# A change to a kernel

A Trainium2 kernel in Tile. Each change is traced through the code before it is run; then its result is given, and at the end why.

## The inputs

From the reference program:

~~~python
D_MODEL = 1024
BATCH = 1
SEQ = 256
DEPTH = 1
HEAD_DIM = 64
FOX_HEADS = 8
NSA_HEADS = 8
NSA_KV_GROUPS = 2
NSA_HPG = NSA_HEADS // NSA_KV_GROUPS
FOX_WIDTH = FOX_HEADS * HEAD_DIM
NSA_WIDTH = NSA_HEADS * HEAD_DIM
NSA_KV_WIDTH = NSA_KV_GROUPS * HEAD_DIM
CMP_BLOCK = 32
CMP_STRIDE = 16
SEL_BLOCK = 64
SEL_TOPN = 16
WINDOW = 512
FOX_Q_BLOCK = 128
NSA_Q_BLOCK = 64
REL_BUCKETS = 32
REL_MAX_DIST = 128
N_EXPERTS = 32
TOP_K = 4
D_EXPERT = D_MODEL
SWIGLU_LIMIT = 7.0
SWIGLU_ALPHA = 1.702
MOE_BLOCK = 256
RMS_EPS = 1e-6
NEG = -1e30
BIG = 1e9
IN_SIZES = (FOX_WIDTH, FOX_WIDTH, FOX_WIDTH, FOX_HEADS, NSA_WIDTH,
            NSA_KV_WIDTH, NSA_KV_WIDTH, NSA_KV_WIDTH, NSA_KV_WIDTH, NSA_KV_WIDTH, NSA_KV_WIDTH,
            3 * NSA_HEADS, D_MODEL, D_MODEL)
IN_WIDTH = sum(IN_SIZES)
kernel_name = "hybrid_fox_nsa_moe_block"
_drawn_inputs = setup_inputs
def setup_inputs(seed: int = 0) -> dict:
    key = jax.random.key(seed)
    ks = jax.random.split(key, 32)
    f32 = jnp.float32
    L, D, E, F = DEPTH, D_MODEL, N_EXPERTS, D_EXPERT
    def nrm(k, shape, s):
        return jax.random.normal(k, shape, f32) * s
    return {
        "x": nrm(ks[0], (BATCH, SEQ, D), 1.0),
        "c": nrm(ks[1], (BATCH, D), 1.0),
        "w_ada": nrm(ks[2], (L, D, 6 * D), 0.5 * D ** -0.5),
        "b_ada": nrm(ks[3], (L, 6 * D), 0.02),
        "g_mix_pre": 1.0 + nrm(ks[4], (L, D), 0.05),
        "g_mix_post": 1.0 + nrm(ks[5], (L, D), 0.05),
        "w_in": nrm(ks[6], (L, D, IN_WIDTH), D ** -0.5),
        "b_forget": jax.random.uniform(ks[7], (L, FOX_HEADS), f32, 3.0, 6.0),
        "pe_k": nrm(ks[8], (L, CMP_BLOCK, HEAD_DIM), 0.5),
        "pe_v": nrm(ks[9], (L, CMP_BLOCK, HEAD_DIM), 0.5),
        "w_cmp_k": nrm(ks[10], (L, CMP_BLOCK * HEAD_DIM, HEAD_DIM), (CMP_BLOCK * HEAD_DIM) ** -0.5),
        "w_cmp_v": nrm(ks[11], (L, CMP_BLOCK * HEAD_DIM, HEAD_DIM), (CMP_BLOCK * HEAD_DIM) ** -0.5),
        "w_fox_proj": nrm(ks[12], (L, FOX_WIDTH, D), FOX_WIDTH ** -0.5),
        "w_nsa_proj": nrm(ks[13], (L, NSA_WIDTH, D), NSA_WIDTH ** -0.5),
        "w_mix_out": nrm(ks[14], (L, D, D), D ** -0.5),
        "rel_bias": nrm(ks[15], (REL_BUCKETS, NSA_HEADS), 0.5),
        "g_ffn_pre": 1.0 + nrm(ks[16], (L, D), 0.05),
        "g_ffn_post": 1.0 + nrm(ks[17], (L, D), 0.05),
        "w_router": nrm(ks[18], (L, D, E), D ** -0.5),
        "b_router": nrm(ks[19], (L, E), 0.01),
        "w_gate": nrm(ks[20], (L, E, D, F), D ** -0.5),
        "b_gate": nrm(ks[21], (L, E, F), 0.01),
        "w_up": nrm(ks[22], (L, E, D, F), D ** -0.5),
        "b_up": nrm(ks[23], (L, E, F), 0.01),
        "w_down": nrm(ks[24], (L, E, F, D), F ** -0.5),
        "b_down": nrm(ks[25], (L, E, D), 0.01),
    }
def setup_inputs(seed=0):
    import zlib
    import numpy as np
    out = dict(_drawn_inputs(seed))
    spreads = {}
    factors = {'pe_k': 8.0,
     'g_ffn_post': 4.176,
     'b_router': 3.065,
     'b_gate': 8.0,
     'b_up': 8.0,
     'b_down': 8.0}
    for name, (base, spread) in spreads.items():
        noise = np.random.default_rng([zlib.crc32(name.encode()), seed]).standard_normal(out[name].shape)
        drawn = base * np.exp(spread * noise) if base else spread * noise
        out[name] = __import__('jax').numpy.asarray(drawn.astype(out[name].dtype))
    for name, factor in factors.items():
        out[name] = (out[name] * factor).astype(out[name].dtype)
    return out
~~~

## The kernel

This version passes the check below. Parts that the changes do not touch are left out, as marked.

~~~python
import math
from contextlib import ExitStack
import numpy as np
import concourse.bass as bass
import concourse.tile as tile
from concourse import mybir
from concourse._compat import with_exitstack
F32 = mybir.dt.float32
F32R = mybir.dt.float32r
BF = mybir.dt.bfloat16
I32 = mybir.dt.int32
U32 = mybir.dt.uint32
AF = mybir.ActivationFunctionType
OP = mybir.AluOpType
AX = mybir.AxisListType
ET = mybir.EngineType
S, D = 256, 1024
KT = D // 128
NE, TOPK = 32, 4
NBUCKET, MAXDIST = 32, 128
# ... lines 21 to 28 stand in the diff
def shape_constants():
    c = np.zeros((128, C_NP), np.float32)
    f = np.zeros((128, C_NF), np.float32)
    p = np.arange(128)
    c[:, C_ID:C_ID + 128] = np.eye(128)
    f[:, C_U:C_U + 128] = p[:, None] <= p[None, :]
    f[:, C_CM + 128:C_CM + 256] = np.where(p[None, :] <= p[:, None], 0.0, NEG)
    c[:, C_IOTA:C_IOTA + 128] = p[None, :] + 1
    f[:, C_BD:C_BD + 8] = (p[:, None] // 16) == np.arange(8)[None, :]
# ... lines 38 to 47 stand in the diff
    b = np.zeros((32, 768), np.float32)
    dist = 255 - np.arange(384)
    n = np.maximum(dist, 0)
    large = 16 + (np.log(np.maximum(n, 1).astype(np.float32) / np.float32(16.0))
                  / np.float32(math.log(MAXDIST / 16)) * np.float32(16.0)).astype(np.int32)
    bucket = np.where(n < 16, n, np.minimum(large, NBUCKET - 1))
    ok = dist >= 0
    b[bucket[ok], np.arange(384)[ok]] = 1.0
    b[:8, 384:] = np.where(ok, 0.0, NEG)[None, :]
    return np.concatenate([c, f], 1), b
@with_exitstack
def block_kernel(ctx: ExitStack, tc: tile.TileContext, consts_d, buck_d, params_d, relb_d, x_d, xT_d, wada_d, win1_d, win2_d, win3_d,
                 wc_d, wfox_d, wnsa_d, wmix_d, wr_d, bias_d, wg_d, wu_d, wd_d, out_d):
    nc = tc.nc
    PS = bass.MemoryType.PSUM
    pers = ctx.enter_context(tc.tile_pool(name="pers", bufs=1, side="left"))
    pz = ctx.enter_context(tc.tile_pool(name="two", bufs=1, side="left"))
    A_BUFS, B_BUFS, C_BUFS, SPLITS = 7, 5, 3, 3
    poolA = ctx.enter_context(tc.tile_pool(name="strA", bufs=A_BUFS, side="left"))
    ring = [(poolA, "wa")] * A_BUFS
    ring_pos = [0]
    def stream(src, cut=False):
        pool, tag = ring[ring_pos[0] % len(ring)]
        ring_pos[0] += 1
        t = pool.tile([128, 2048], F32, name=tag, tag=tag, **({"bufs": SPLITS} if tag == "sp" else {}))
        n, cols = src.shape[1], src.shape[2]
        v = t[:, :n * cols].rearrange("p (a b) -> p a b", a=n)
        if cut:
            nc.sync.dma_start(v[:, :n // 2, :], src[:, :n // 2, :])
            nc.sync.dma_start(v[:, n // 2:, :], src[:, n // 2:, :])
        else:
            nc.sync.dma_start(v, src)
        return v
    def tile_of(src, n):
        return src.rearrange("p (n c) -> p n c", n=n)
    frA = ctx.enter_context(ExitStack())
    fa = frA.enter_context(tc.tile_pool(name="frA", bufs=1, side="right"))
# ... lines 85 to 87 left out
    fb = frB.enter_context(tc.tile_pool(name="frB", bufs=1, side="right"))
# ... lines 89 to 92 left out
    cst = pers.tile([128, C_NP], F32, name="cst")
    nc.sync.dma_start(cst, consts_d[:, :C_NP])
    xt = pers.tile([128, 2, D], F32, name="xt")
    nc.sync.dma_start(xt, x_d.rearrange("(i p) d -> p i d", p=128))
    ident = cst[:, C_ID:C_ID + 128]
    iota1 = cst[:, C_IOTA:C_IOTA + 128]
# ... lines 99 to 132 left out
        for _ in range(3):
# ... lines 134 to 137 left out
        nc.scalar.activation(scr, src, AF.Square, accum_out=ss)
# ... lines 139 to 145 left out
        ps = ps_pj("cbp")
# ... lines 147 to 151 left out
    ss = pers.tile([128, 2, 2], F32, name="xss")
    for i in range(2):
        for h in range(2):
            square_sum(xt[:, i, h * 512:(h + 1) * 512], xn[i][:, h * 512:(h + 1) * 512], ss[:, i, h:h + 1])
    rx = [rsqrt(ss[:, i], f"xrs{i}") for i in range(2)]
    for i in range(2):
        nc.scalar.mul(xn[i], xt[:, i, :], rx[i])
    pb = ps_t("bps")
    nc.tensor.matmul(pb[:8, :384], relb, buck[:, :384], start=True, stop=True)
    rrev = fb.tile([8, 384], F32, name="rrev", tag="p0", bufs=2)
    nc.vector.tensor_tensor(rrev, pb[:8, :384], buck[:8, 384:], op=OP.add)
    scr = tc.dram_tile([8, 384], F32, name="scr")
    nc.scalar.dma_start(scr, rrev)
    adaT = pers.tile([128, 48], F32, name="adaT")
    def ada(v, qs=range(4)):
        for q in qs:
            for r in range(2):
                n = 8 * v + 2 * q + r
                w = ada_w[v, q][:, r, :]
                nc.vector.tensor_tensor_reduce(out=w, in0=w, in1=cb_, scale=1.0,
                                               scalar=par[:, P_BADA + n:P_BADA + n + 1], op0=OP.mult, op1=OP.add,
                                               accum_out=adaT[:, n:n + 1])
    SH1, SC1, GA1, SH2, SC2, GA2 = (adaT[:, 8 * i:8 * i + 8] for i in range(6))
    a1 = pers.tile([128, KT], F32, name="a1")
    BLK = ["fk", "fq", "fv", "mf0", "mf1", "mn0", "mn1"]
    blk_w = {}
    def load_blk(i):
        blk_w[BLK[i]] = [stream(tile_of(win3_d[2 * i + h], 4)) for h in range(2)]
    nc.sync.dma_start(cstF, consts_d[:, C_NP:])
# ... lines 181 to 188 stand in the diff
    hlo = pz.tile([128, KT, S], F32R, name="hlo", tag="hzl")
    def split(w, n, cols):
        t = pz.tile([128, 2, 1024], F32R, name="wsp", tag="sp", bufs=SPLITS)
        hi, lo = t[:, 0, :], t[:, 1, :]
        hv = hi[:, :n * cols].rearrange("p (a b) -> p a b", a=n)
        lv = lo[:, :n * cols].rearrange("p (a b) -> p a b", a=n)
        nc.scalar.copy(hv, w)
        nc.vector.tensor_tensor(lv, w, hv.bitcast(F32), op=OP.subtract)
        return hv, lv
    def mm_T(ps, q, hv, lv):
        for k2 in range(2):
            kt = 2 * q + k2
            for ct in range(4):
                o = ps[ct // 2][:, (ct % 2) * 256:(ct % 2 + 1) * 256]
                c = slice(ct * 128, (ct + 1) * 128)
                nc.tensor.matmul(o, hv[:, k2, c], hhi[:, kt, :], start=(kt == 0 and ct % 2 == 0), stop=False,
                                 skip_group_check=True)
                nc.tensor.matmul(o, hv[:, k2, c], hlo[:, kt, :], start=False, stop=False, skip_group_check=True)
                nc.tensor.matmul(o, lv[:, k2, c], hhi[:, kt, :], start=False, stop=(kt == KT - 1),
                                 skip_group_check=True)
    def mm_N(ps, q, hv, lv):
        cols = hv.shape[2]
        for k2 in range(2):
            kt = 2 * q + k2
            for i in range(2):
                t = slice(i * 128, (i + 1) * 128)
                nc.tensor.matmul(ps[i][:, :cols], hhi[:, kt, t], hv[:, k2, :], start=(kt == 0), stop=False)
                nc.tensor.matmul(ps[i][:, :cols], hlo[:, kt, t], hv[:, k2, :], start=False, stop=False)
                nc.tensor.matmul(ps[i][:, :cols], hhi[:, kt, t], lv[:, k2, :], start=False, stop=(kt == KT - 1))
# ... lines 218 to 220 left out
        ps = [ps_pj("pjT") for _ in range(2)]
# ... lines 222 to 226 left out
        ps = [ps_pj("pjN") for _ in range(2)]
# ... lines 228 to 233 left out
    for q in range(4):
# ... lines 235 to 244 left out
        for k2 in range(2):
            kt = 2 * q + k2
            src = pt[:, k2 * 256:(k2 + 1) * 256]
# ... lines 248 to 273 left out
    nc.scalar.activation(lf, lf, AF.Exp, scale=-1.0)
    gts = fb.tile([128, 2, 24], F32, name="gts")
    nc.scalar.activation(gts, zg, AF.Exp, scale=-1.0)
# ... lines 277 to 306 left out
    def ev_cmp(b, ps):
        if b == 0:
            for a, (dst, off) in enumerate(((xpk, P_PEK), (xpv, P_PEV))):
                for par_ in range(2):
                    for g in range(2):
                        src = ps[64 * g:64 * g + 64, a, :]
# ... lines 313 to 341 left out
        def f(b, ps):
            nc.scalar.mul(dst[:, 2 * b:2 * b + 2, :], ps, 0.125)
        return f
    def ev_copy(dst):
        def f(b, ps):
            nc.vector.tensor_copy(dst[:, 2 * b:2 * b + 2, :], ps)
# ... lines 348 to 369 left out
    nc.vector.tensor_reduce(mc, lc, axis=AX.X, op=OP.max)
    nc.vector.tensor_tensor(lc, lc, mc[:, :, None].to_broadcast([128, 16, 16]), op=OP.subtract)
    nc.scalar.activation(lc, lc, AF.Exp)
    nc.vector.tensor_reduce(mc, lc, axis=AX.X, op=OP.add)
# ... lines 374 to 415 left out
    def attend(L, v, ops, first, last):
# ... lines 417 to 420 left out
        p0 = fb.tile([128, 2, 256], F32, name="p0", tag="p0", bufs=2)
# ... lines 422 to 427 left out
        for g in range(2):
            nc.tensor.matmul(ops[64 * g:64 * g + 64, 0:256], v(g, 0), p0[:, g, :], start=first, stop=False,
                             skip_group_check=True)
        for g in range(2):
            nc.tensor.matmul(ops[64 * g:64 * g + 64, 128:256], v(g, 1), p1[:, g, :], start=False, stop=last,
                             skip_group_check=True)
# ... lines 434 to 436 left out
    def nsa_pair(j):
        ops = ps_o("nO")
        nc.tensor.matmul(ops[:, :S], vbd[:, 2 * j:2 * j + 2, :].rearrange("p g d -> p (g d)"), pcT, start=True, stop=False,
                         skip_group_check=True)
# ... lines 441 to 447 left out
    def fox_pair(j):
        def decay(sps):
            for g in range(2):
                h = 2 * j + g
                for i, o, n in ((1, 0, 256), (0, 256, 128)):
                    nc.tensor.matmul(sps[:, g, o:o + n], hsn[:, h:h + 1].to_broadcast([128, 128]), XC[:, 0:n],
                                     start=False, stop=False, skip_group_check=True)
                    nc.tensor.matmul(sps[:, g, o:o + n], XC[:, i * 128:(i + 1) * 128],
                                     hs[:, h:h + 1].to_broadcast([128, n]), start=False, stop=True,
                                     skip_group_check=True)
# ... lines 458 to 465 left out
        def f(b, ps):
            (nc.scalar.copy if b else nc.vector.tensor_copy)(mg[:, 4 * c + 2 * b:4 * c + 2 * b + 2, :], ps)
# ... lines 468 to 492 left out
    poolB = ctx.enter_context(tc.tile_pool(name="strB", bufs=B_BUFS, side="left", reuse_waits="tile"))
# ... lines 494 to 517 left out
    for half in range(2):
        for br, ws in (("f", w_fox), ("n", w_nsa)):
            ps = ps_s("oP")
            for a in range(2):
                hv, lv = split(ws[a][:, :, half * 512:(half + 1) * 512], 2, 512)
                for k2 in range(2):
                    j = 2 * a + k2
                    for ct in range(4):
                        o = ps[:, ct // 2, (ct % 2) * 256:(ct % 2 + 1) * 256]
                        c = slice(ct * 128, (ct + 1) * 128)
                        nc.tensor.matmul(o, hv[:, k2, c], y_hi[br][:, j, :], start=(j == 0 and ct % 2 == 0), stop=False,
                                         skip_group_check=True)
                        nc.tensor.matmul(o, hv[:, k2, c], y_lo[br][:, j, :], start=False, stop=False,
                                         skip_group_check=True)
                        nc.tensor.matmul(o, lv[:, k2, c], y_hi[br][:, j, :], start=False, stop=(j == 3),
                                         skip_group_check=True)
            for b in range(2):
                n0 = 4 * half + 2 * b
                src = ps[:, b, :].rearrange("p (a t) -> p a t", a=2)
# ... lines 537 to 558 left out
    def route(src, h, i, buf, acc):
# ... lines 560 to 563 left out
        for g in range(4):
            nc.tensor.matmul(acc[32 * g:32 * g + 32, i * 128:(i + 1) * 128], wr2[:, 4 * h + g, :],
                             buf[:, g * 128:(g + 1) * 128], start=(h == 0 and i == 0), stop=(h == 1),
                             skip_group_check=True, tile_position=(0, 32 * g))
# ... lines 568 to 586 left out
    poolC = ctx.enter_context(tc.tile_pool(name="strC", bufs=C_BUFS, side="left", reuse_waits="tile"))
    frE = ctx.enter_context(ExitStack())
    fe = frE.enter_context(tc.tile_pool(name="frE", bufs=1, side="right", reuse_waits="tile"))
# ... lines 590 to 593 left out
    for h in range(2):
        parts = {}
        for a, i in [(0, 0), (0, 1), (1, 0), (1, 1), (2, 0), (3, 0), (2, 1), (3, 1)]:
# ... lines 597 to 599 left out
            with ExitStack() as order:
                if (a, i) == (2, 1):
                    order.enter_context(tc.issue_after(last.ins))
                for k2 in range(2):
# ... lines 604 to 607 left out
                    last = nc.tensor.matmul(mx[i][:, h, :], zhi[:, kt, t], lv[:, k2, :], start=False,
                                            stop=(kt == KT - 1))
        for i in range(2):
            square_sum(mx[i][:, h, :], ps_o("sq"), ss[:, i, h:h + 1])
            nc.vector.tensor_tensor(mgs[h][:, i, :], mx[i][:, h, :], G1[:, h * 512:(h + 1) * 512], op=OP.mult)
        for i in range(2):
            route(mgs[h][:, i, :], h, i, fe.tile([128, 512], F32, name="mTc", tag="mTc", bufs=2), prm)
    r1 = [rsqrt(ss[:, i], f"mrs{i}") for i in range(2)]
    prl = gather_groups(prm, fe, "rMp")
    ss2 = pers.tile([128, 2, 2], F32, name="yss")
    for i in range(2):
        for b in range(2):
            c = slice(b * 512, (b + 1) * 512)
            nc.vector.scalar_tensor_tensor(xt[:, i, c], mgs[b][:, i, :], r1[i], xt[:, i, c], op0=OP.mult, op1=OP.add)
            square_sum(xt[:, i, c], ps_pj("sq"), ss2[:, i, b:b + 1])
    for i in range(2):
        nc.vector.scalar_tensor_tensor(xlg[:, i, :], prl[:, i * 32:i * 32 + 32], r1[i], xlg[:, i, :], op0=OP.mult,
                                       op1=OP.add)
    r2 = [rsqrt(ss2[:, i], f"yrs{i}") for i in range(2)]
    lg = pers.tile([128, 2, 32], F32, name="lg")
    for i in range(2):
        nc.vector.scalar_tensor_tensor(lg[:, i, :], xlg[:, i, :], r2[i], rcb, op0=OP.mult, op1=OP.add)
    v8 = pers.tile([128, 2, 8], F32, name="v8")
    i8 = pers.tile([128, 2, 8], U32, name="i8")
    for i in range(2):
        nc.vector.max(v8[:, i, :], lg[:, i, :])
# ... lines 634 to 640 stand in the diff
        nc.vector.tensor_tensor(oh[:, i], cst[:, C_IOTA:C_IOTA + 32][:, :, None].to_broadcast([128, 32, 4]),
# ... lines 642 to 648 stand in the diff
    nc.tensor.matmul(pq[:, 0:32], ub[:, 0, :], Mb[:, 0, :], start=True, stop=True)
    nc.tensor.matmul(pq[:, 32:64], ub[:, 1, :], Mb[:, 0, :], start=True, stop=False)
    nc.tensor.matmul(pq[:, 32:64], ub[:, 0, :], Mb[:, 1, :], start=False, stop=True)
    nc.tensor.matmul(pq[:, 64:96], ub[:, 1, :], Mb[:, 0, :], start=True, stop=False)
    nc.tensor.matmul(pq[:, 64:96], ub[:, 1, :], Mb[:, 1, :], start=False, stop=True)
    pos = pers.tile([128, 2, 32], F32, name="pos")
    nc.vector.tensor_tensor(pos, pq[:, :64].rearrange("p (i e) -> p i e", i=2), M, op=OP.mult)
    cnt = pers.tile([1, 32], I32, name="cnt")
    nc.vector.tensor_copy(cnt, pq[0:1, 64:96])
    cmaxf = pers.tile([1, 1], F32, name="cmaxf")
    nc.vector.tensor_reduce(cmaxf, pq[0:1, 64:96], axis=AX.X, op=OP.max)
    cmax = pers.tile([1, 1], I32, name="cmax")
# ... lines 661 to 664 left out
    ring[:] = ([(poolB, "wb")] * 3 + [(poolA, "wa")] * 5 + [(poolC, "wc")] * C_BUFS + [(poolA, "wa")] * 2
               + [(poolB, "wb")] * 2 + [(pz, "sp")] * SPLITS)
    ring_pos[0] = 0
    mo = ctx.enter_context(tc.tile_pool(name="moe", bufs=1, side="right", reuse_waits="tile"))
    pm = ctx.enter_context(tc.tile_pool(name="psM", bufs=1, space=PS))
    res = {}
    def new_yacc():
        res["y"] = pz.tile([128, 2, D], F32, name="yacc", tag="hzh")
        nc.gpsimd.memset(res["y"], 0.0)
    def ps_w(name="pw"):
        return pm.tile([128, 512], F32, name=name, tag="pw", bufs=4)
    def ps_x(name="px"):
        return pm.tile([128, 512], F32, name=name, tag="px", bufs=2)
# ... lines 678 to 693 stand in the diff
                else:
                    dve = nc.vector.tensor_scalar(xg[:, kt, :], src, a2[:, kt:kt + 1], SH2[:, kt:kt + 1], op0=OP.mult,
                                                  op1=OP.add)
        return pe, act_, dve
    def glu(gps, act):
        n = act.shape[1]
        nc.vector.tensor_scalar(act, gps, LIMIT, None, op0=OP.min)
        sgm = mo.tile([128, 512], F32, name="sgm", tag="sgm")[:, :n]
        nc.scalar.activation(sgm, act, AF.Sigmoid, scale=ALPHA)
        nc.vector.tensor_tensor(act, act, sgm, op=OP.mult)
    def lift(ups, act):
        nc.vector.tensor_scalar(ups, ups, -LIMIT, LIMIT, op0=OP.max, op1=OP.min)
        nc.vector.scalar_tensor_tensor(act, ups, 1.0, act, op0=OP.add, op1=OP.mult)
    def weigh(dps, wsl, hi, lo):
        nc.scalar.activation(hi, dps, AF.Copy, scale=wsl)
        nc.vector.scalar_tensor_tensor(lo, dps, wsl, hi.bitcast(F32), op0=OP.mult, op1=OP.subtract)
    def add_slots(ps, ys, st, i, h, start, stop):
        for n in range(2):
            nc.tensor.matmul(ps, st[:, i * 128:(i + 1) * 128], ys[n][:, h * 512:(h + 1) * 512],
                             start=(start and n == 0), stop=(stop and n == 1))
    def combine(ys, st):
        for i in range(2):
            for h in range(2):
                cps = ps_c("cc")
# ... lines 718 to 781 stand in the diff
        return [stream(rows_src(w[e], 2 * a, 2), cut=w is wd_d and e == NE - 1 and a == 3) for a in range(4)]
    first = [stream(rows_src(wg_d[0], 2 * a, 2)) for a in (2, 3)]
    ahead = {}
    for w, e in ((wu_d, 0), (wg_d, 1), (wu_d, 1), (wd_d, 0)):
        ahead[w.name, e] = load_w(w, e)
    two = []
    for a, tag in enumerate(("hzh", "hzl")):
        t = pz.tile([128, 2, D], F32, name="w" + tag, tag=tag)
# ... lines 790 to 889 stand in the diff
        with tc.If(nc.values_load(cmax, min_val=0, max_val=S) > 128, preferred_fallthrough_block=False):
# ... lines 891 to 904 stand in the diff
    nc.scalar.activation(s4, e4, AF.Sigmoid, scale=-1.0)
    nc.scalar.activation(e4, e4, AF.Sigmoid)
    nc.vector.reciprocal(s4, s4)
    nc.vector.tensor_tensor(e4, e4, s4, op=OP.mult)
    den = pers.tile([128, 2], F32, name="den")
# ... lines 910 to 934 stand in the diff
            load_ada(5, (q,))
            ada(5, (q,))
# ... lines 937 to 943 stand in the diff
                    nc.tensor.transpose(pt[:, k * 128:(k + 1) * 128],
# ... lines 945 to 973 stand in the diff
            nc.vector.tensor_tensor(yg[i][:, c], total[i, h], G2[:, c], op=OP.mult)
    r = [rsqrt(ss[:, i], f"ors{i}") for i in range(2)]
    for i in range(2):
        for h in range(2):
            c = slice(h * 512, (h + 1) * 512)
            nc.vector.scalar_tensor_tensor(xt[:, i, c], yg[i][:, c], r[i], xt[:, i, c], op0=OP.mult, op1=OP.add)
            nc.sync.dma_start(out_d[i * 128:(i + 1) * 128, c], xt[:, i, c])
def kernel(**inputs):
    import concourse.bacc as _bacc
    from concourse.bass_utils import run_bass_kernel_spmd as _run
    a = {k: np.asarray(v) for k, v in inputs.items()}
    f = lambda n: np.ascontiguousarray(a[n][0])
    col = lambda v: np.ascontiguousarray(v.reshape(-1, 128).T)
    rep = lambda v: np.broadcast_to(v.reshape(1, -1), (128, v.size))
    def pe(v):
        w = v.reshape(16, 2, 64).transpose(2, 1, 0).reshape(64, 32)
        return np.concatenate([w, w], 0)
    c, b = shape_constants()
    params = np.concatenate([col(a["c"][0]), col(a["b_ada"][0]), col(a["g_mix_pre"][0]), col(a["g_mix_post"][0]),
                             col(a["g_ffn_pre"][0]), col(a["g_ffn_post"][0]), pe(a["pe_k"][0]), pe(a["pe_v"][0]),
# ... lines 994 to 998 left out
    nq = cut("nq", 512).reshape(D, 2, 4, 64).transpose(0, 2, 1, 3).reshape(D, 512)
    w_in = np.concatenate([cut("vsl", 128), cut("vwn", 128), cut("ff", 8), cut("ng", 24),
# ... lines 1001 to 1003 left out
    def tiles(v, k, cols):
        v = v.reshape(*v.shape[:-2], v.shape[-2] // (128 * k), k, 128, v.shape[-1] // cols, cols)
        v = np.moveaxis(v, (-5, -2, -3, -4, -1), (-5, -4, -3, -2, -1))
        return v.reshape(*v.shape[:-2], k * cols)
    w_ada = tiles(a["w_ada"][0].T, 2, D)[:, 0]
    w_in3 = tiles(w_in[:, 1312:], 4, 512).transpose(1, 0, 2, 3).reshape(14, 128, 2048)
    experts = lambda n: tiles(a[n][0], 2, D)[:, :, 0]
    mats = lambda v: tiles(v, 2, D)[:, 0]
    arrays = {
        "consts": c, "bucket_consts": b, "params": params, "rel_bias": a["rel_bias"],
        "x": a["x"][0], "xT": tiles(a["x"][0].T, KT, S)[0, 0], "w_ada": w_ada,
        "w_in1": tiles(w_in[:, :800], 2, 800)[:, 0], "w_in2": tiles(w_in[:, 800:1312], 2, 512)[:, 0], "w_in3": w_in3, "w_cmp": np.concatenate([cmpw("w_cmp_k"), cmpw("w_cmp_v")], 1),
        "w_fox_proj": mats(a["w_fox_proj"][0]),
# ... lines 1017 to 1023 stand in the diff
    feed, args = {}, []
    for n, v in arrays.items():
        v = np.ascontiguousarray(v)
        feed[f"in_{n}_dram"] = v
        args.append(nc.dram_tensor(f"in_{n}_dram", v.shape, mybir.dt.from_np(v.dtype), kind="ExternalInput").ap())
    args.append(nc.dram_tensor("out_0_dram", (S, D), F32, kind="ExternalOutput").ap())
    with tile.TileContext(nc) as tc:
        block_kernel(tc, *args)
    r = _run(nc, [feed], core_ids=[0])
    return r.results[0]["out_0_dram"].reshape(1, S, D)
~~~

## The check

Each version is built for the chip and then run in the instruction-level simulator with its race detector on. The run must end, and the outputs must be finite and agree with the reference within bounds. A version can fail by a data race, a semaphore race, a deadlock, NaN or inf, wrong values, a read of memory that it has not written, or a refusal by the build. The simulator fills memory that was never written with NaN and refuses most reads of bytes that still belong to an earlier tile. Tile gives a tile its slot at its first write; tiles of one tag take their slots in the order in which the code first writes them, while other ready work may be reordered; a deadlock over slots is found when the kernel is built. The race detector takes semaphore waits and drains, with what follows from them, as order. Queue order serves between TensorE's matmuls and transposes, except in the row-tile case below; on another engine it does not order a compute instruction's write after an earlier compute instruction's read, whatever the distance. It also counts as data races, when nothing orders them, two engines on one PSUM bank and 32-partition quadrant, reads included; two matmuls from different row tiles of one tiling mode into one bank and quadrant; and two Pool instructions in which different Q7 cores both read or both write the same 16 partitions, the cores being counted from each operand's start partition. A wait on an engine's compute instruction covers its earlier compute instructions. Most reads of SBUF or PSUM bytes last written under another tensor's name are refused, padding included.

## Change 1, to the kernel above

~~~diff
--- before.py
+++ after.py
@@ -21,8 +21,8 @@
 NEG = -1e30
 EPS = 1e-6
 LIMIT, ALPHA = 7.0, 1.702
-CH = 64
-C_ID, C_IOTA, C_SLOT, C_ES, C_QM, C_NP = 0, 128, 256, 259, 291, 297
+SL = 32
+C_ID, C_IOTA, C_SLOT, C_ES, C_NP = 0, 128, 256, 259, 291
 C_U, C_CM, C_BD, C_RV, C_HS, C_FL, C_NF = 0, 128, 384, 392, 394, 402, 530
 P_C, P_BADA, P_GPRE, P_GPOST, P_GFPRE, P_GFPOST, P_PEK, P_PEV, P_BF, P_BR, P_N = (
     0, 8, 56, 64, 72, 80, 88, 120, 152, 160, 192)
@@ -38,10 +38,8 @@
     f[:, C_RV] = p >= 31
     f[:, C_RV + 1] = 1.0
     c[:, C_SLOT] = p % 32 + 1
-    c[:, C_SLOT + 1] = p % 64 + 1
+    c[:, C_SLOT + 1] = np.where(p < 128 - SL, p + SL + 1, -1)
     c[:, C_SLOT + 2] = p + 1
-    c[:, C_QM:C_QM + 4] = (p[:, None] // 32) == np.arange(4)[None, :]
-    c[:, C_QM + 4:C_QM + 6] = (p[:, None] // 64) == np.arange(2)[None, :]
     f[:, C_HS:C_HS + 8] = ((p[:, None] % 32) == np.arange(8)[None, :]) & (p[:, None] < 96)
     c[:, C_ES:C_ES + 32] = (p[:, None] % 32) == np.arange(32)[None, :]
     f[:, C_FL:C_FL + 128] = np.eye(128)[::-1]
@@ -181,8 +179,17 @@
     btr = stream(bass.AP(tensor=scr.tensor, offset=scr.offset, ap=[[1, 128], [384, 8], [1, 256]]))
     wc = stream(wc_d.rearrange("p (r d) -> p r d", r=32))
     wck, wcv = wc[:, 0:16, :], wc[:, 16:32, :]
-    biasf = pers.tile([96, D], F32, name="biasf")
-    nc.sync.dma_start(biasf, bias_d)
+    bb = pers.tile([96, 3, D], BF, name="bb")
+    es3 = pers.tile([96, 32], BF, name="es3")
+    nc.gpsimd.tensor_copy(es3, cst[:96, C_ES:C_ES + 32])
+    bsrc = [stream(tile_of(bias_d[:, 0:2 * D], 2)), stream(tile_of(bias_d[:, 2 * D:], 1))]
+    for m in range(3):
+        bs = bsrc[m // 2][:96, m % 2, :]
+        nc.gpsimd.tensor_copy(bb[:, m, :], bs)
+        for g in (1, 2, 2):
+            r = slice(32 * g, 32 * g + 32)
+            nc.gpsimd.tensor_tensor(bs[r, :], bs[r, :], bb[r, m, :], op=OP.subtract)
+            nc.gpsimd.tensor_copy(bb[r, m, :], bs[r, :])
     wr = fa.tile([128, KT, 32], F32, name="wr")
     nc.sync.dma_start(wr, wr_d.rearrange("p (k e) -> p k e", k=KT))
     hhi = pz.tile([128, KT, S], F32R, name="hhi", tag="hzh")
@@ -634,7 +641,7 @@
         nc.vector.max_index(i8[:, i, :], v8[:, i, :], lg[:, i, :])
     f8 = pers.tile([128, 2, 8], F32, name="f8")
     nc.vector.tensor_scalar(f8, i8, 1.0, None, op0=OP.add)
-    oh = fa.tile([128, 2, 32, 4], F32, name="oh")
+    oh = fe.tile([128, 2, 32, 4], F32, name="oh")
     M = pers.tile([128, 2, 32], F32, name="M")
     Mb = pers.tile([128, 2, 32], BF, name="Mb")
     for i in range(2):
@@ -642,7 +649,7 @@
                                 f8[:, i, None, 0:4].to_broadcast([128, 32, 4]), op=OP.is_equal)
     nc.vector.tensor_reduce(M, oh, axis=AX.X, op=OP.add)
     nc.vector.tensor_copy(Mb, M)
-    ub = fa.tile([128, 2, 128], BF, name="ub")
+    ub = fe.tile([128, 2, 128], BF, name="ub")
     nc.vector.tensor_copy(ub[:, 0, :], ucum)
     nc.vector.tensor_copy(ub[:, 1, :], ones)
     pq = ps_t("pq")
@@ -678,16 +685,17 @@
     def ps_c(name="pcc"):
         return pm.tile([128, 512], F32, name=name, tag="pcc", bufs=2)
     def gather(ohs, xg):
+        n = ohs.shape[2]
         for b in range(2):
             ps = ps_x("gx")
             for k in range(4):
                 kt = 4 * b + k
                 for i in range(2):
-                    pe = nc.tensor.matmul(ps[:, k * 128:(k + 1) * 128], xt[:, i, kt * 128:(kt + 1) * 128], ohs[:, i],
+                    pe = nc.tensor.matmul(ps[:, k * n:(k + 1) * n], xt[:, i, kt * 128:(kt + 1) * 128], ohs[:, i],
                                           start=(i == 0), stop=(i == 1))
             for k in range(4):
                 kt = 4 * b + k
-                src = ps[:, k * 128:(k + 1) * 128]
+                src = ps[:, k * n:(k + 1) * n]
                 if k % 2:
                     act_ = nc.scalar.activation(xg[:, kt, :], src, AF.Identity, bias=SH2[:, kt:kt + 1],
                                                 scale=a2[:, kt:kt + 1])
@@ -718,64 +726,57 @@
                 add_slots(cps, ys, st, i, h, True, True)
                 dst = res["y"][:, i, h * 512:(h + 1) * 512]
                 nc.vector.tensor_tensor(dst, cps, dst, op=OP.add)
-    def slot_rows(e, st, shift, col):
+    def slots(st, e, n, col, shift):
         pb_ = ps_x("pb")
-        nc.tensor.matmul(pb_[:, :S], esel[:, e:e + 1].to_broadcast([32, 128]), posT, start=True, stop=True)
-        nc.vector.tensor_scalar(st, pb_[:, :S], -float(shift), cst[:, C_SLOT + col:C_SLOT + col + 1], op0=OP.add,
-                                op1=OP.is_equal)
-    def onehot(e, c, reps):
-        oh1 = mo.tile([128, 2, 128], F32, name="oh1", tag="oh1")
-        w = 128 // reps
+        k = 128 // n
+        for d in range(n):
+            nc.tensor.matmul(pb_[d * k:(d + 1) * k, :], es3[:, e + d:e + d + 1].to_broadcast([96, k]), rw, start=True,
+                             stop=True, skip_group_check=True, tile_position=(0, d * k))
+        src = pb_[:, 0:S]
+        ids = cst[:, C_SLOT + col:C_SLOT + col + 1]
+        if shift:
+            nc.vector.tensor_scalar(st, src, -float(shift), ids, op0=OP.add, op1=OP.is_equal)
+        else:
+            nc.vector.tensor_scalar(st, src, ids, None, op0=OP.is_equal)
+        wsl = mo.tile([128, 1], F32, name="wsl", tag="wsl", bufs=3)
+        wst = mo.tile([128, S], F32, name="wst", tag="sgm")
+        nc.vector.tensor_tensor_reduce(out=wst, in0=st.bitcast(F32), in1=pb_[:, S:2 * S], scale=1.0, scalar=0.0,
+                                       op0=OP.mult, op1=OP.add, accum_out=wsl)
+        return wsl
+    def onehot(oh, e, first, n):
         for i in range(2):
             src = pos[:, i, e:e + 1]
-            if c:
+            if first:
                 pc_ = mo.tile([128, 1], F32, name="posc", tag="posc", bufs=2)
-                nc.vector.tensor_scalar(pc_, src, -128.0 * c, None, op0=OP.add)
+                nc.vector.tensor_scalar(pc_, src, -float(first), None, op0=OP.add)
                 src = pc_
-            nc.vector.tensor_scalar(oh1[:, i, :].rearrange("p (a s) -> p a s", a=reps),
-                                    iota1[:, None, :w].to_broadcast([128, reps, w]), src, r2[i], op0=OP.is_equal,
-                                    op1=OP.mult)
-        return oh1
-    def slot_weights(e, c, reps):
-        oh1 = onehot(e, c, reps)
-        wsl = mo.tile([128, 4], F32, name="wsl", tag="wsl", bufs=2)
-        pw_ = ps_x("pwsl")
-        for i in range(2):
-            nc.tensor.matmul(pw_[:, 0:1], oh1[:, i], W[:, i, e:e + 1], start=(i == 0), stop=(i == 1))
-        if reps == 1:
-            nc.vector.tensor_copy(wsl[:, 0:1], pw_[:, 0:1])
-        else:
-            q = C_QM if reps == 4 else C_QM + 4
-            nc.vector.tensor_scalar(wsl[:, 0:reps], cst[:, q:q + reps], pw_[:, 0:1], None, op0=OP.mult)
-        return wsl
+            nc.vector.tensor_scalar(oh[:, i, :], iota1[:, :n], src, r2[i], op0=OP.is_equal, op1=OP.mult)
     def turn(act, aT):
         n = act.shape[1]
         pt = ps_x("aTp")
         for b in range(n // 128):
             nc.tensor.transpose(pt[:, b * 128:(b + 1) * 128], act[:, b * 128:(b + 1) * 128], ident)
         nc.scalar.copy(aT[:, 0:n], pt[:, 0:n])
-    def products(ps, e, m, lhs, w, reps):
-        M, N = 128 // reps, min(512, D // reps)
-        for r in range(reps):
-            k = slice(32 * m, 32 * m + 32)
-            nc.tensor.matmul(ps[r * M:(r + 1) * M, :N], cst[k, C_ES + e:C_ES + e + 1].to_broadcast([32, M]),
-                             biasf[k, r * N:(r + 1) * N], start=True, stop=False, skip_group_check=True,
-                             tile_position=(32 * m, r * M))
+    Q = D // 4
+    def products(ps, e, m, lhs, w):
+        for r in range(4):
+            nc.tensor.matmul(ps[r * SL:(r + 1) * SL, :Q], es3[:, e:e + 1].to_broadcast([96, SL]),
+                             bb[:, m, r * Q:(r + 1) * Q], start=True, stop=False, skip_group_check=True,
+                             tile_position=(0, r * SL))
         for kt in range(KT):
-            for r in range(reps):
-                nc.tensor.matmul(ps[r * M:(r + 1) * M, :N], lhs(kt), w[kt // 2][:, kt % 2, r * N:(r + 1) * N],
-                                 start=False, stop=(kt == KT - 1), skip_group_check=True, tile_position=(0, r * M))
+            for r in range(4):
+                nc.tensor.matmul(ps[r * SL:(r + 1) * SL, :Q], lhs(kt), w[kt // 2][:, kt % 2, r * Q:(r + 1) * Q],
+                                 start=False, stop=(kt == KT - 1), skip_group_check=True, tile_position=(0, r * SL))
     def products_128(ps, e, m, lhs, w):
-        k = slice(32 * m, 32 * m + 32)
         for h in range(2):
-            nc.tensor.matmul(ps[h], cst[k, C_ES + e:C_ES + e + 1].to_broadcast([32, 128]),
-                             biasf[k, h * 512:(h + 1) * 512], start=True, stop=False)
+            nc.tensor.matmul(ps[h], es3[:, e:e + 1].to_broadcast([96, 128]), bb[:, m, h * 512:(h + 1) * 512],
+                             start=True, stop=False)
         for kt in range(KT):
-            rows = w(kt) if callable(w) else w[kt // 2][:, kt % 2, :]
+            rows = w(kt)
             for h in range(2):
                 nc.tensor.matmul(ps[h], lhs(kt), rows[:, h * 512:(h + 1) * 512], start=False, stop=(kt == KT - 1))
     engs = [ET.PE, ET.Activation, ET.DVE]
-    xg, rv, act, ysst = {}, {}, {}, {}
+    xg, rv, act, wts = {}, {}, {}, {}
     def load_w(w, e):
         if (w.name, e) in ahead:
             return ahead.pop((w.name, e))
@@ -790,100 +791,84 @@
         nc.sync.dma_start(t, rows_src(wg_d[0], 2 * a, 2))
         two.append(t)
     ahead[wg_d.name, 0] = two + first
-    def by_count(e, few, many):
-        with tc.If(rv[e] > CH, preferred_fallthrough_block=False) as cmp:
-            many()
-        with cmp.Else():
-            with tc.If(rv[e] > 32, preferred_fallthrough_block=False) as cmp2:
-                few(2)
-            with cmp2.Else():
-                few(4)
-    def gather_pair(e):
-        o2 = mo.tile([128, 2, 2, CH], F32, name="oh2", tag="oh2")
-        for i in range(2):
-            for d in range(2):
-                nc.vector.tensor_scalar(o2[:, i, d], iota1[:, :CH], pos[:, i, e + d:e + d + 1], r2[i], op0=OP.is_equal,
-                                        op1=OP.mult)
-        x2 = mo.tile([128, KT, 2, CH], F32, name="xg2", tag="xg", bufs=2)
-        last = gather(o2.rearrange("p i d s -> p i (d s)"), x2.rearrange("p k e s -> p k (e s)"))
+    def gather4(e):
+        o4 = mo.tile([128, 2, 128], F32, name="oh1", tag="oh1")
+        for d in range(4):
+            onehot(o4[:, :, d * SL:(d + 1) * SL], e + d, 0, SL)
+        x4 = mo.tile([128, KT, 128], F32, name="xg4", tag="xg")
+        last = gather(o4, x4)
         with ExitStack() as order:
             for ins in last:
                 order.enter_context(tc.issue_after(ins.ins))
-            for d in range(2):
-                xg[e + d] = x2[:, :, d, :]
+            for d in range(4):
+                xg[e + d] = x4[:, :, d * SL:(d + 1) * SL]
                 rv[e + d] = nc.values_load(cnt[0:1, e + d:e + d + 1], engines=engs)
     def big(name):
         return mo.tile([128, D], F32, name=name, tag="big")
-    def gate_full(ps, w, e, c, x1, a):
-        gather(onehot(e, c, 1), x1)
-        products_128(ps, e, 0, lambda kt: x1[:, kt, :], w)
-        for h in range(2):
-            glu(ps[h], a[:, h * 512:(h + 1) * 512])
-    def up_full(ps, w, e, x1, a):
-        products_128(ps, e, 1, lambda kt: x1[:, kt, :], w)
-        for h in range(2):
-            lift(ps[h], a[:, h * 512:(h + 1) * 512])
-    def turn_full(a, aT):
-        for h in range(2):
-            turn(a[:, h * 512:(h + 1) * 512], aT[:, h * 512:(h + 1) * 512])
-    def down_full(dps, w, e, c, aT, ys, st):
-        products_128(dps, e, 2, lambda kt: aT[:, kt * 128:(kt + 1) * 128], w)
-        wsl = slot_weights(e, c, 1)
-        slot_rows(e, st, 128 * c, 2)
-        for h in range(2):
-            weigh(dps[h], wsl[:, 0:1], ys[0][:, h * 512:(h + 1) * 512], ys[1][:, h * 512:(h + 1) * 512])
-    def new_ps():
-        return [ps_w() for _ in range(2)]
-    def new_act():
-        return mo.tile([128, D], F32, name="act", tag="act", bufs=2)
     def new_ys():
         t = pz.tile([128, 2, D], F32R, name="ys", tag="hzl")
-        return [t[:, n, :] for n in range(2)], mo.tile([128, S], F32R, name="st", tag="st")
-    def new_x1():
-        return big("xg1").rearrange("p (k s) -> p k s", k=KT)
-    def expert_gate(e):
-        w, ps = load_w(wg_d, e), new_ps()
-        act[e], x1 = new_act(), new_x1()
-        xg[e] = xg[e], x1
-        def few(reps):
-            n = D // reps
-            products(ps[0], e, 0, lambda kt: xg[e][0][:, kt, 0:128 // reps], w, reps)
-            glu(ps[0][:, :n], act[e][:, 0:n])
-        by_count(e, few, lambda: gate_full(ps, w, e, 0, x1, act[e]))
-    def expert_up(e, before):
-        w, ps = load_w(wu_d, e), new_ps()
-        def few(reps):
-            before()
-            n = D // reps
-            products(ps[0], e, 1, lambda kt: xg[e][0][:, kt, 0:128 // reps], w, reps)
-            lift(ps[0][:, :n], act[e][:, 0:n])
-        def many():
-            before()
-            up_full(ps, w, e, xg[e][1], act[e])
-        by_count(e, few, many)
-    def expert_down(e, w):
-        ys, st = ysst[e] = new_ys()
-        aT, dps = big("aT"), new_ps()
-        def few(reps):
-            n = D // reps
-            turn(act[e][:, 0:n], aT[:, 0:n])
-            av = aT[:, 0:n].rearrange("p (b r s) -> p b r s", b=n // 128, r=reps)
-            products(dps[0], e, 2, lambda kt: av[:, kt % (n // 128), kt // (n // 128), :], w, reps)
-            wsl = slot_weights(e, 0, reps)
-            slot_rows(e, st, 0, 0 if reps == 4 else 1)
-            s = mo.tile([128, 512], F32, name="s", tag="sgm")[:, :n]
-            nc.scalar.copy(s, dps[0][:, :n])
-            for r in range(reps):
-                c = slice(r * n, (r + 1) * n)
-                weigh(s, wsl[:, r:r + 1], ys[0][:, c], ys[1][:, c])
-        def many():
-            turn_full(act[e], aT)
-            down_full(dps, w, e, 0, aT, ys, st)
-        by_count(e, few, many)
+        return [t[:, n, :] for n in range(2)]
+    def new_st():
+        return mo.tile([128, S], F32R, name="st", tag="st", bufs=2)
+    def rest(e, f):
+        with tc.If(rv[e] > SL, preferred_fallthrough_block=False):
+            f(1)
+            with tc.If(rv[e] > 2 * SL, preferred_fallthrough_block=False):
+                f(2)
+                with tc.If(rv[e] > 3 * SL, preferred_fallthrough_block=False):
+                    f(3)
+    def gate(e, x, w, a):
+        ps = ps_w()
+        products(ps, e, 0, lambda kt: x[:, kt, :], w)
+        glu(ps[:, :Q], a)
+    def up(e, x, w, a):
+        ps = ps_w()
+        products(ps, e, 1, lambda kt: x[:, kt, :], w)
+        lift(ps[:, :Q], a)
+    def down(e, a, w, y, p0):
+        aT = mo.tile([128, Q], F32, name="aT", tag="aT", bufs=2)
+        turn(a, aT)
+        av = aT.rearrange("p (b r s) -> p b r s", b=2, r=4)
+        ps = ps_w()
+        products(ps, e, 2, lambda kt: av[:, kt % 2, kt // 2, :], w)
+        for r in range(4):
+            (nc.scalar.copy if r % 2 else nc.vector.tensor_copy)(y[p0:p0 + SL, r * Q:(r + 1) * Q],
+                                                                 ps[r * SL:(r + 1) * SL, :Q])
+    def split_slots(y, wsl):
+        ys = new_ys()
+        for h in range(2):
+            c = slice(h * 512, (h + 1) * 512)
+            weigh(y[:, c], wsl, ys[0][:, c], ys[1][:, c])
+        return ys
+    def rest_front(e, wg, wu):
+        a3 = mo.tile([128, 3, Q], F32, name="act3", tag="act3")
+        xr = mo.tile([128, KT, 96], F32, name="xr", tag="big")
+        def f(c):
+            if c == 1:
+                o3 = mo.tile([128, 2, 96], F32, name="oh3", tag="oh1")
+                onehot(o3, e, SL, 96)
+                gather(o3, xr)
+            x, a = xr[:, :, (c - 1) * SL:c * SL], a3[:, c - 1, :]
+            gate(e, x, wg, a)
+            up(e, x, wu, a)
+        rest(e, f)
+        return a3
+    def rest_back(e, a3, wd):
+        with tc.If(rv[e] > SL, preferred_fallthrough_block=False):
+            y = big("y3")
+            nc.vector.memset(y, 0.0)
+            st = new_st()
+            wsl = slots(st, e, 1, 1, 0)
+            down(e, a3[:, 0, :], wd, y, 0)
+            with tc.If(rv[e] > 2 * SL, preferred_fallthrough_block=False):
+                down(e, a3[:, 1, :], wd, y, SL)
+                with tc.If(rv[e] > 3 * SL, preferred_fallthrough_block=False):
+                    down(e, a3[:, 2, :], wd, y, 2 * SL)
+            combine(split_slots(y, wsl), st)
     def overflow():
         def rows_of(w, e):
             def f(kt):
-                t = mo.tile([128, D], F32, name="wrow", tag="xg", bufs=2)
+                t = mo.tile([128, D], F32, name="wrow", tag="xg")
                 nc.sync.dma_start(t, w[e][kt // 2][:, kt % 2 * D:(kt % 2 + 1) * D])
                 return t
             return f
@@ -891,14 +876,31 @@
             for e in range(NE):
                 r_e = nc.values_load(cnt[0:1, e:e + 1], min_val=0, max_val=S)
                 with tc.If(r_e > 128, preferred_fallthrough_block=False):
-                    x1, a, aT = new_x1(), pz.tile([128, 2, D], F32, name="acto", tag="hzl")[:, 0, :], big("aT")
-                    gate_full(new_ps(), rows_of(wg_d, e), e, 1, x1, a)
-                    up_full(new_ps(), rows_of(wu_d, e), e, x1, a)
-                    turn_full(a, aT)
-                    ys, st = new_ys()
-                    down_full(new_ps(), rows_of(wd_d, e), e, 1, aT, ys, st)
+                    o1 = mo.tile([128, 2, 128], F32, name="oh1", tag="oh1")
+                    onehot(o1, e, 128, 128)
+                    x1 = big("xg1").rearrange("p (k s) -> p k s", k=KT)
+                    a = pz.tile([128, 2, D], F32, name="acto", tag="hzl")[:, 0, :]
+                    gather(o1, x1)
+                    ps = [ps_w() for _ in range(2)]
+                    products_128(ps, e, 0, lambda kt: x1[:, kt, :], rows_of(wg_d, e))
+                    for h in range(2):
+                        glu(ps[h], a[:, h * 512:(h + 1) * 512])
+                    ps = [ps_w() for _ in range(2)]
+                    products_128(ps, e, 1, lambda kt: x1[:, kt, :], rows_of(wu_d, e))
+                    for h in range(2):
+                        lift(ps[h], a[:, h * 512:(h + 1) * 512])
+                    aT = big("aT")
+                    for h in range(2):
+                        turn(a[:, h * 512:(h + 1) * 512], aT[:, h * 512:(h + 1) * 512])
+                    ps = [ps_w() for _ in range(2)]
+                    products_128(ps, e, 2, lambda kt: aT[:, kt * 128:(kt + 1) * 128], rows_of(wd_d, e))
+                    st = new_st()
+                    wsl = slots(st, e, 1, 2, 128)
+                    ys = new_ys()
+                    for h in range(2):
+                        weigh(ps[h], wsl, ys[0][:, h * 512:(h + 1) * 512], ys[1][:, h * 512:(h + 1) * 512])
                     combine(ys, st)
-    gather_pair(0)
+    gather4(0)
     e4 = pers.tile([128, 2, 4], F32, name="e4")
     s4 = pers.tile([128, 2, 4], F32, name="s4")
     nc.vector.tensor_tensor(e4, v8[:, :, 0:4], v8[:, :, 0:1].to_broadcast([128, 2, 4]), op=OP.subtract)
@@ -910,25 +912,31 @@
     nc.vector.tensor_reduce(den, e4, axis=AX.X, op=OP.add)
     nc.vector.reciprocal(den, den)
     nc.vector.tensor_tensor(e4, e4, den[:, :, None].to_broadcast([128, 2, 4]), op=OP.mult)
-    W = pers.tile([128, 2, 32], F32, name="W")
+    W = mo.tile([128, 2, 3, 32], F32, name="W", tag="act3")
     oh = mo.tile([128, 2, 32, 4], F32, name="ohW", tag="oh1")
     for i in range(2):
         nc.vector.tensor_tensor(oh[:, i], cst[:, C_IOTA:C_IOTA + 32][:, :, None].to_broadcast([128, 32, 4]),
                                 f8[:, i, None, 0:4].to_broadcast([128, 32, 4]), op=OP.is_equal)
         nc.vector.tensor_tensor(oh[:, i], oh[:, i], e4[:, i, None, :].to_broadcast([128, 32, 4]), op=OP.mult)
-    nc.vector.tensor_reduce(W, oh, axis=AX.X, op=OP.add)
-    r2i = pers.tile([128, 2], F32, name="r2i")
-    for i in range(2):
-        nc.vector.reciprocal(r2i[:, i:i + 1], r2[i])
-        nc.vector.tensor_scalar(W[:, i, :], W[:, i, :], r2i[:, i:i + 1], None, op0=OP.mult)
+    nc.vector.tensor_reduce(W[:, :, 0, :], oh, axis=AX.X, op=OP.add)
+    for g in (1, 2):
+        nc.vector.tensor_copy(W[:, :, g, :], W[:, :, 0, :])
     pqt = ps_x("pqT")
     for i in range(2):
         nc.tensor.transpose(pqt[:32, i * 128:(i + 1) * 128], pos[:, i, :], ident)
-    esel = pers.tile([32, 32], BF, name="esel")
-    nc.vector.tensor_copy(esel, cst[:32, C_ES:C_ES + 32])
-    posT = pers.tile([32, S], BF, name="posT")
-    nc.vector.tensor_copy(posT, pqt[:32, :S])
+        nc.tensor.transpose(pqt[:96, S + i * 128:S + (i + 1) * 128], W[:, i, :, :].rearrange("p g e -> p (g e)"), ident)
+    rw = mo.tile([96, 2 * S], BF, name="rw")
+    nc.gpsimd.memset(rw, 0.0)
+    nc.vector.tensor_copy(rw[:32, 0:S], pqt[:32, 0:S])
+    wT = mo.tile([96, S], F32, name="wT", tag="sgm")
+    nc.vector.tensor_copy(wT, pqt[:96, S:2 * S])
+    nc.vector.tensor_copy(rw[:, S:2 * S], wT)
+    for g in (1, 2, 2):
+        r = slice(32 * g, 32 * g + 32)
+        nc.vector.tensor_tensor(wT[r, :], wT[r, :], rw[r, S:2 * S], op=OP.subtract)
+        nc.vector.tensor_copy(rw[r, S:2 * S], wT[r, :])
     gp2 = pers.tile([128, KT], F32, name="gp2")
+    done, wu = None, {}
     for e in range(NE + 1):
         if NE - 10 < e < NE - 1 and e % 2 == 0:
             q = (e - NE + 8) // 2
@@ -937,7 +945,7 @@
         if e == NE - 1:
             nc.vector.tensor_tensor(gp2, GA2, par[:, P_GFPOST:P_GFPOST + 8], op=OP.mult)
         if e == NE:
-            G2 = mo.tile([128, D], F32, name="G2", tag="act", bufs=2)
+            G2 = big("G2")
             for b in range(2):
                 pt = ps_x("gT2")
                 for k in range(4):
@@ -945,29 +953,44 @@
                                         gp2[:, 4 * b + k:4 * b + k + 1].to_broadcast([128, 128]), ident)
                 nc.scalar.copy(G2[:, b * 512:(b + 1) * 512], pt)
         if e < NE:
-            expert_gate(e)
+            wg = load_w(wg_d, e)
+            a = mo.tile([128, Q], F32, name="act", tag="act", bufs=2)
+            gate(e, xg[e], wg, a)
             if e == 0:
                 new_yacc()
-            if e % 2 == 1 and e + 1 < NE:
-                gather_pair(e + 1)
-            expert_up(e, (lambda: combine(*ysst[e - 2])) if e > 1 else (lambda: None))
+            if done is not None:
+                combine(*done)
+                done = None
+            wu = load_w(wu_d, e)
+            up(e, xg[e], wu, a)
+            if e % 4 == 3 and e + 1 < NE:
+                gather4(e + 1)
+            act[e] = a, rest_front(e, wg, wu)
         if e:
             w = load_w(wd_d, e - 1)
             if e == NE - 1:
                 ahead[wd_d.name, e] = load_w(wd_d, e)
                 overflow()
-            if e == NE:
-                total = {(i, h): (ps_w if h else ps_c)("tot") for i in range(2) for h in range(2)}
-                for (i, h), ps in total.items():
-                    nc.tensor.matmul(ps, ident, res["y"][:, i, h * 512:(h + 1) * 512], start=True, stop=False)
-                    add_slots(ps, *ysst[NE - 2], i, h, False, False)
-            expert_down(e - 1, w)
+            p = e - 1
+            if p % 4 == 0:
+                y4 = mo.tile([128, D], F32, name="y4", tag="y4")
+            if p % 4 == 1:
+                st4 = new_st()
+                wsl4 = slots(st4, p - 1, 4, 0, 0)
+            down(p, act[p][0], w, y4, SL * (p % 4))
+            if p % 4 == 3 and p < NE - 1:
+                done = split_slots(y4, wsl4), st4
+            rest_back(p, act.pop(p)[1], w)
+    total = {(i, h): (ps_w if h else ps_c)("tot") for i in range(2) for h in range(2)}
     for (i, h), ps in total.items():
-        add_slots(ps, *ysst[NE - 1], i, h, False, True)
+        nc.tensor.matmul(ps, ident, res["y"][:, i, h * 512:(h + 1) * 512], start=True, stop=False)
+    ys = split_slots(y4, wsl4)
+    for (i, h), ps in sorted(total.items(), key=lambda x: x[0][1]):
+        add_slots(ps, ys, st4, i, h, False, True)
     ss = pers.tile([128, 2, 2], F32, name="oss")
-    yg = [mo.tile([128, D], F32, name="yg0", tag="big"), mo.tile([128, D], F32, name="yg1", tag="act", bufs=2)]
-    for i in range(2):
-        sq = mo.tile([128, D], F32, name="osq", tag="xg", bufs=2)
+    yg = [poolA.tile([128, D], F32, name="yg", tag="wa") for i in range(2)]
+    for i in range(2):
+        sq = poolA.tile([128, D], F32, name="osq", tag="wa")
         for h in range(2):
             c = slice(h * 512, (h + 1) * 512)
             square_sum(total[i, h], sq[:, c], ss[:, i, h:h + 1])
@@ -1017,7 +1040,7 @@
         "w_nsa_proj": mats(a["w_nsa_proj"][0].reshape(2, 4, 64, D).transpose(1, 0, 2, 3).reshape(512, D)),
         "w_mix_out": mats(a["w_mix_out"][0]),
         "w_router": a["w_router"][0].reshape(KT, 128, NE).transpose(1, 0, 2).reshape(128, KT * NE),
-        "biases": np.concatenate([a["b_gate"][0], a["b_up"][0], a["b_down"][0]], 0),
+        "biases": np.tile(np.concatenate([a["b_gate"][0], a["b_up"][0], a["b_down"][0]], 1), (4, 1)),
         "w_gate": experts("w_gate"), "w_up": experts("w_up"), "w_down": experts("w_down"),
     }
     nc = _bacc.Bacc("TRN2", target_bir_lowering=False, num_devices=1)
~~~

### Trace

1. Hunks in diff order.
 - Constants: `CH` becomes `SL = 32`, the `C_QM` columns go, and `C_SLOT+1` becomes p+33 for p < 96, else -1.
 - Biases: `biasf` gives way to `bb` [96,3,1024] BF, filled on Pool from two more `stream` tiles (tag "wa"), and `es3` [96,32] BF, filled on Pool from `cst`.
 - Routing: `oh` and `ub` move from `fa` to `fe`.
 - `gather`: width n replaces 128.
 - `slots` and `onehot` replace `slot_rows` and `slot_weights` (tags "px", "wsl" with 3 buffers, "sgm").
 - `products`: always four column tiles, with K=96 bias matmuls.
 - `gather4` (tags "oh1", "xg"), `rest_front` (tags "act3", "big", "oh1") and `rest_back` (tag "big", "st" with 2 buffers) are new. `overflow` is inlined.
 - `W` goes under "act3"; `rw` and `wT` are new.
 - Main loop: reordered around `rest_front`, `down` and `rest_back`. The tail uses `poolA`. The host side tiles `biases` to [128, 3072].

2. Do the bias loads fit? `tile_of(bias_d[:, 0:2 * D], 2)` is [128,2,1024], 2048 columns and a full stream tile; the second is [128,1,1024]. `bsrc[m // 2][:96, m % 2, :]` picks (0,0), (0,1), (1,0). For `g in (1, 2, 2)`, rows 32..63 hold the first residue and rows 64..95 the second, so hi, mid and lo add up through `es3`, whose row p is one at column p%32. The values are right.

3. What of Pool's cores there? `nc.gpsimd.tensor_copy(bb[:, m, :], bs)` starts at partition 0, so cores 4 and 5 serve 64..95. The last `nc.gpsimd.tensor_copy(bb[r, m, :], bs[r, :])` starts at 64, so cores 0 and 1 serve 64..95. Within one m, the subtract reads what the copy wrote, so a dependency calls for a wait. From m=0's last copy to m=1's first, the bytes are disjoint (`bb[:, 0]` against `bb[:, 1]`, `bs` columns 0..1023 against 1024..2047), so no byte dependency asks for one. The Trainium skill's GPSIMD page states that consecutive Pool instructions are no barrier between Q7 cores. Under the check's rule on the same 16 partitions this pair can count as a race, unless a wait orders it, which is not visible. This stays open as a possible data race.

4. `slots` with n=4: k=32, four matmuls of [96,32] by [96,512], each output [32,512] F32, exactly one bank, at `tile_position=(0, d * k)`. They share one row tile and use different column quadrants. `rw` is written in full: `memset`, then rows 0..31 for the positions, then `rw[:, S:2 * S]`, then the residues. Positions up to 256 are exact in BF. `tensor_tensor_reduce` has one PSUM input, `pb_`; `st` is in SBUF. Legal.

5. `products`: Q=256, `ps[r * SL:(r + 1) * SL, :Q]`, r=0..3, each quadrant opened by its bias matmul with start=True. A start clears only its own quadrant of the bank. Every tile now sits at row position 0, so row tiles do not clash.

6. Slot numbers: group p=0..3 has `y4` rows SL*(p%4), and `C_SLOT` is p%32+1, covering slots 1..32. In `rest_back`, rows 0..95 map to 33..128, and rows 96..127 have id -1, which meets no position (0 or more). `nc.vector.memset(y, 0.0)` covers the 32-row blocks that inner Ifs skip. No unwritten read.

7. Now the lifetimes of the one-buffer tags in `mo` (`bufs=1`), traced through the loop. For e < NE the order is `gate`, `combine`, `up`, perhaps `gather4`, then `act[e] = a, rest_front(e, wg, wu)`. Only after that, under `if e:`, come `down(p, act[p][0], ...)` and `rest_back(p, act.pop(p)[1], w)` with p = e-1.
 - "act": `bufs=2`; `a` of e=1 is written while `a` of e=0 waits for `down(0)`. Two slots suffice.
 - "act3": `a3 = mo.tile([128, 3, Q], F32, name="act3", tag="act3")` carries no `bufs`, so it has one slot.

8. First trips for "act3". `W` takes the slot first; its last reads are the transposes into `pqt`, so it is freed before the loop. e=0: `rest_front(0)` writes a3 of expert 0 through `glu(ps[:, :Q], a)` inside `tc.If(rv[e] > SL...)`. No `rest_back` runs at e=0. e=1: `rest_front(1)` first writes a3 of expert 1, which needs the slot. a3 of expert 0 is released only after all its accessors, among them `down(e, a3[:, 0, :], wd, y, 0)` in `rest_back(0)`, traced later in the same trip. A middle trip, e=15, has the same pattern with 15 against 14. At e=31, `rest_front(31)` stands before `rest_back(30)`.

9. Could the scheduler place `rest_back(0)` ahead of `rest_front(1)`? Each is an If, scheduled as one unit. Tag "big" also has one slot: `xr` in `rest_front(1)` is first written before `y3` in `rest_back(0)` in the code, and first writes within a tag keep code order. So `y3` of 0 has to follow `xr` of 1, inside the unit that waits for a3 of 0, which waits for `rest_back(0)`. The cycle closes in either order. Could a false condition spare it? Slots and releases are settled when the kernel is built, whatever `cnt` holds. Nothing copies a3 elsewhere, and `act.pop` is only Python bookkeeping.

10. Remaining one-slot tags. "xg": `gather4(e + 1)` comes after `up(e)` for e%4==3, the last reader of the old `x4`. "oh1": local uses only. "y4": written for p=4k..4k+3 and read by `split_slots` at p=4k+3, before the next `y4`; the last group is read after the loop. "aT" has 2 buffers. "st": `st4` lives over a group beside at most one `rest_back` tile; two suffice until `done` is consumed at the next trip's `combine`, before a new `st4`. "wsl" has 3. The total of SBUF cannot be formed, since other tiles are left out.

11. Ranking. The "act3" cycle arises at e=1 on any schedule and is met during the build. The Pool core pairing of step 3 needs a run and depends on unseen wait placement, so it ranks second. The forecast is a slot deadlock: expert 1's `a3` waits for expert 0's, whose last reader is issued behind it.

Verdict before the run: it deadlocks (chance of passing: 6 in 100).

### Result

The version deadlocked.

~~~text
DeadlockException: Deadlock detected!
Tile wc_4114 (needed by I-4115, InstDMACopy from kernel.py::77) is waiting for a slot of tag 'wc' (without tag= or offset=, a tile's tag is its name) of pool 'strC' (bufs=3); all of that tag's slots are held by wc_2683, wc_2685, wc_2687.
Tile sp_4355 (needed by I-4356, InstDMACopy from kernel.py::77) is waiting for a slot of tag 'sp' (without tag= or offset=, a tile's tag is its name) of pool 'two' (bufs=3); all of that tag's slots are held by sp_2697, sp_2699, sp_2701.
Tile act3_3243 (needed by I-3245, BassTileConditionalBlock from kernel.py::814) is waiting for a slot of tag 'act3' (without tag= or offset=, a tile's tag is its name) of pool 'moe' (bufs=1); all of that tag's slots are held by act3_2884.
Tile wa_3793 (needed by I-3794, InstDMACopy from kernel.py::77) is waiting for a slot of tag 'wa' (without tag= or offset=, a tile's tag is its name) of pool 'strA' (bufs=7); all of that tag's slots are held by wa_2679, wa_2681, wa_2689, wa_2691, wa_3745, wa_3789, wa_3791.
Tile wb_4351 (needed by I-4352, InstDMACopy from kernel.py::77) is waiting for a slot of tag 'wb' (without tag= or offset=, a tile's tag is its name) of pool 'strB' (bufs=5); all of that tag's slots are held by wb_2693, wb_2695, wb_3739, wb_3741, wb_3743.
If the tiles on a line above must be live at the same time, raise bufs= for their tag or give some of them another tag.
  line 1053, in kernel: with tile.TileContext(nc) as tc:
~~~

## Trying a fix

Steps 7 to 9 found this: `act3_3243` is `rest_front(1)`'s, `act3_2884`, held in the single slot, expert 0's; the `wa`, `wb`, `wc` and `sp` waits follow. `rest_back` must precede the next `rest_front`. Two like holds are mended: `done`'s "hzl" across `rest_back`, and `G2`'s "big" across `y3`.

~~~diff
--- before.py
+++ after.py
@@ -946,5 +946,5 @@
             nc.vector.tensor_tensor(gp2, GA2, par[:, P_GFPOST:P_GFPOST + 8], op=OP.mult)
         if e == NE:
-            G2 = big("G2")
+            G2 = mo.tile([128, D], F32, name="G2", tag="xg")
             for b in range(2):
                 pt = ps_x("gT2")
@@ -966,5 +966,5 @@
             if e % 4 == 3 and e + 1 < NE:
                 gather4(e + 1)
-            act[e] = a, rest_front(e, wg, wu)
+            act[e] = a, None
         if e:
             w = load_w(wd_d, e - 1)
@@ -979,7 +979,9 @@
                 wsl4 = slots(st4, p - 1, 4, 0, 0)
             down(p, act[p][0], w, y4, SL * (p % 4))
+            rest_back(p, act.pop(p)[1], w)
             if p % 4 == 3 and p < NE - 1:
                 done = split_slots(y4, wsl4), st4
-            rest_back(p, act.pop(p)[1], w)
+        if e < NE:
+            act[e] = a, rest_front(e, wg, wu)
     total = {(i, h): (ps_w if h else ps_c)("tot") for i in range(2) for h in range(2)}
     for (i, h), ps in total.items():
~~~

Every `a3` is now read before the next is written, `done` is split after `rest_back` and combined before another `ys`, and `G2` takes the finished "xg" slot. No SBUF is added. Weights live longer: 12 stream tiles in a usual trip and 16 at e = 31, within the ring of 18. The main remaining risk is step 3's Pool pairing, which the deadlock hid, with left-out lines behind it. Chance of passing: 62 in 100.

The patched version deadlocked.

~~~text
DeadlockException: Deadlock detected!
Tile st_22094 (needed by I-21910, BassTileConditionalBlock from kernel.py::875) is waiting for a slot of tag 'st' (without tag= or offset=, a tile's tag is its name) of pool 'moe' (bufs=2); only 1 of that tag's slots is held (by st_21276), but this control-flow block can't start until as many are free as its body uses.
If the tiles on a line above must be live at the same time, raise bufs= for their tag or give some of them another tag.
  line 1055, in kernel: with tile.TileContext(nc) as tc:
~~~

### A second try, on top of the first

The first cause was right: the `act3` wait is gone, and a fault it hid shows. `st_22094` belongs to `overflow`, called at e = NE - 1. `st4 = new_st()` was taken at p = 29 and is read by `add_slots` after the loop, so it is likely `st_21276`. Change 1 keeps it in tag "st" with `bufs=2`; the 32 experts in the outer If call `new_st()` in turn, and the message wants as many slots free as the body uses. One is held, so the body evidently uses both. `wsl4` stands likewise in tag "wsl" of three beside the body's own `wsl` tiles. A repair can keep tiles held over the block out of the tags its body turns through. Separate tags do so within the same slots: one plus one for "st", one plus two for "wsl".

~~~diff
--- before.py
+++ after.py
@@ -739,5 +739,5 @@
         else:
             nc.vector.tensor_scalar(st, src, ids, None, op0=OP.is_equal)
-        wsl = mo.tile([128, 1], F32, name="wsl", tag="wsl", bufs=3)
+        wsl = mo.tile([128, 1], F32, name="wsl", tag=f"wsl{n}", bufs=2 if n == 1 else 1)
         wst = mo.tile([128, S], F32, name="wst", tag="sgm")
         nc.vector.tensor_tensor_reduce(out=wst, in0=st.bitcast(F32), in1=pb_[:, S:2 * S], scale=1.0, scalar=0.0,
@@ -809,6 +809,6 @@
         t = pz.tile([128, 2, D], F32R, name="ys", tag="hzl")
         return [t[:, n, :] for n in range(2)]
-    def new_st():
-        return mo.tile([128, S], F32R, name="st", tag="st", bufs=2)
+    def new_st(tag="st"):
+        return mo.tile([128, S], F32R, name="st", tag=tag)
     def rest(e, f):
         with tc.If(rv[e] > SL, preferred_fallthrough_block=False):
@@ -976,5 +976,5 @@
                 y4 = mo.tile([128, D], F32, name="y4", tag="y4")
             if p % 4 == 1:
-                st4 = new_st()
+                st4 = new_st("st4")
                 wsl4 = slots(st4, p - 1, 4, 0, 0)
             down(p, act[p][0], w, y4, SL * (p % 4))
~~~

No tile held across `overflow` now shares "st" or "wsl" with its body. One "st4" slot is enough: a group's tile is combined at e = 4k + 5 and the next is written at 4k + 6, the last staying for the tail. "xg", "big" and "hzl" are free by then, and the slots total is unchanged. What remains is the Pool pairing of step 3, values never yet run, and left-out lines. Chance of passing: 70 in 100.

The patched version passed the check.

The pass confirms both curing moves together for the check; the patched version was not run on a chip. The "hzl", `G2` and "wsl" hunks were never tested alone. It gives up coding `rest_front(e, wg, wu)` ahead of expert e-1's down product, so gate and up weights stay held longer. The first try's "`rest_back` must precede the next `rest_front`" is too strong: a second "act3" slot, given to `W` too, would also end that wait, if SBUF has the room.

## Why change 1 failed

The rule that decides the first case is stated with the check: tiles of one tag are first written in code order, so in a one-slot tag the old tile's last reader may not depend on the new tile's first write. Before the change, the `act` tile that was carried into the next trip had two slots.

The second fault has another rule, seen in its message: where a body's tiles of a tag hold no slot yet, a control-flow block starts only when that tag has as many slots free as its body uses, so a tile held across the block and not used in it counts against it. Before the change nothing in "st" was held over `overflow`: `combine(*ysst[e - 2])` had used the tile of expert 29, and `expert_down(30)`, which took the next, came after `overflow`. The change spread one `st4` over four experts and so over that block.

On a chip. The build stops while the instructions are being ordered, so no program exists and nothing reaches a chip.

The trace in hindsight. The forecast of a slot deadlock was right, and steps 7 to 9 decided it. Step 10, on the remaining one-slot tags, left out "hzl" (`done` against `rest_back(3)`) and `G2` in "big", two more cycles by the code. Its "two suffice" for "st" counted `st4` beside a `rest_back` tile but not beside the body of `overflow`, and the first try's run refused exactly that. Step 9's answer on a false condition rests on the check, which finds a deadlock over slots when the kernel is built. Step 3's Pool doubt, cores 0 and 1 against 4 and 5 on partitions 64 to 95, rests on waits that are not printed. The patched version keeps those lines and the check did not object; what ordered them is not shown.

To carry over. When a change carries a tile from one loop trip to a consumer in a later one, check for its tag of n slots that no reader of the tile depends, through data or through another shared tag, on the first write of a later tile in that tag that finds the other n - 1 slots still held. A reader coded after such a write is safe only if it can run ahead of it. Then check each control-flow block that the tile is held across: its body needs its own slots of the tag free as well.
